# Hybrid layer: mLSTM, differential attention, cross attention and output projection

A Trainium2 kernel in Tile, and a series of changes to it. Each change is traced through the code, then its result is given.

The kernel normalises `x` and `mem`, transposes them on PE into `hT` and `mT`, and projects them with weights that `split_w` divides into a `hi` and a `lo` part, so that each product is three matmuls. Cross attention, differential attention and the mLSTM branch write their results to `Y` in DRAM, and `product_steps` multiplies them by `w_out`. The large SBUF tiles come from one pool whose tags have fixed slot counts (16 "h", 8 "w", 14 "qk", 4 "vd", 4 "p", 2 "pT", 5 "g"), and PSUM has tags "pj", "o" and "s" with two slots each. The framework adds the waits that tracked reads and writes of a tile need, and a slot is reused only after the last access to the tile that held it. Up to `order.close()`, PE runs its instructions in the order of the code.

## The inputs

The reference program's inputs, by name, type and shape:

~~~text
x: float32 [1, 1024, 1024]
mem: float32 [1, 256, 1024]
norm_g: float32 [1, 1024]
w_in: float32 [1, 1024, 4608]
conv_w: float32 [1, 4, 512]
conv_b: float32 [1, 512]
wq_m: float32 [1, 4, 128, 128]
wk_m: float32 [1, 4, 128, 128]
wv_m: float32 [1, 4, 128, 128]
w_if: float32 [1, 1536, 8]
b_if: float32 [1, 8]
mnorm_g: float32 [1, 512]
skip_m: float32 [1, 512]
lam_q1: float32 [1, 64]
lam_k1: float32 [1, 64]
lam_q2: float32 [1, 64]
lam_k2: float32 [1, 64]
dnorm_g: float32 [1, 512]
mem_norm_g: float32 [1, 1024]
w_mem_kv: float32 [1, 1024, 1024]
w_out: float32 [1, 1536, 1024]
final_g: float32 [1024]
~~~

## The kernel

This version passes the check below. Parts that the changes do not touch are left out, as marked.

~~~python
from contextlib import ExitStack
import concourse.bass as bass
import concourse.tile as tile
from concourse import mybir
from concourse.masks import make_identity
from concourse._compat import with_exitstack
F32 = mybir.dt.float32
F32R = mybir.dt.float32r
BF16 = mybir.dt.bfloat16
AF = mybir.ActivationFunctionType
ALU = mybir.AluOpType
AX = mybir.AxisListType
P = 128
S = 1024
D = 1024
NB = 8
H = 4
EPS = 1e-6
NEG = -1.0e30
LAM_INIT = 0.2
CS = float(P) ** -0.5
POOL_LO = ("wkm0", "wvm01", "wvm11")
BUFS = {"h": 16, "w": 8, "g": 5, "qk": 14, "vd": 4, "p": 4, "pT": 2}
WIDE = ("qk",)
C_XM, C_OM, C_ZM, C_QD, C_KD, C_VD, C_ZD, C_QC, C_ZC = [512 * i for i in range(9)]
@with_exitstack
def hybrid_layer(ctx: ExitStack, tc: tile.TileContext, x, mem, norm_g, w_in, conv_w, conv_b, wq_m, wk_m,
                 wv_m, w_if, b_if, mnorm_g, skip_m, lam_q1, lam_k1, lam_q2, lam_k2, dnorm_g, mem_norm_g,
                 w_mem_kv, w_out, final_g, out):
    nc = tc.nc
    act, dve, pool, pe = nc.scalar, nc.vector, nc.gpsimd, nc.tensor
    load = nc.sync.dma_start
    store = nc.sync.dma_start
    x, mem, w_in, w_mem_kv, w_out, out = x[0], mem[0], w_in[0], w_mem_kv[0], w_out[0], out[0]
    cst = ctx.enter_context(tc.tile_pool(name="cst", bufs=1))
    sm = ctx.enter_context(tc.tile_pool(name="sm", bufs=3))
    ps = ctx.enter_context(tc.tile_pool(name="ps", bufs=2, space=bass.MemoryType.PSUM))
    dr = ctx.enter_context(tc.tile_pool(name="dr", bufs=1, space=bass.MemoryType.DRAM))
    big = ctx.enter_context(tc.tile_pool(name="big", bufs=1))
    def slot(tag, name, dt=F32, n=1024):
        tile_ = big.tile([P, max(n, 1032) if tag in WIDE else n], dt, tag=tag, bufs=BUFS[tag], name=name)
        return tile_[:, :n] if tag in WIDE else tile_
    def half(name):
        return slot("g", name, n=512)
    def pj(name):
        return ps.tile([P, 512], F32, tag="pj", name=name)
    def po(name):
        return ps.tile([P, 512], F32, tag="o", name=name)
    def pbig(name):
        return ps.tile([P, 1024], F32, tag="s", name=name)
    act.preload_act_table_set("natural_log_exp_and_others")
    ident = cst.tile([P, P], F32, name="ident")
    make_identity(nc, ident)
    identb = cst.tile([P, P], BF16, name="identb")
    dve.tensor_copy(out=identb, in_=ident)
    maskb = cst.tile([P, P], BF16, name="maskb")
    dve.memset(maskb, 0.0)
    pool.affine_select(out=maskb, in_=maskb, pattern=[[-1, P]], compare_op=ALU.is_ge, fill=NEG, base=0,
                       channel_multiplier=1)
    mhalf = cst.tile([P, 8], F32, name="mhalf")
    dve.memset(mhalf, -0.5)
    def rsqrt_mean(dst, ssq, n, width, tag):
        t = sm.tile([P, 8], F32, tag="rs", name=f"rs_{tag}")
        dve.tensor_scalar(out=t[:, :width], in0=ssq, scalar1=1.0 / n, scalar2=EPS, op0=ALU.mult, op1=ALU.add)
        pool.tensor_tensor(out=dst, in0=t[:, :width], in1=mhalf[:, :width], op=ALU.pow)
    def split(dst_hi, dst_lo, src):
        act.activation(dst_hi, src, AF.Copy)
        dve.tensor_tensor(out=dst_lo, in0=src, in1=dst_hi.bitcast(F32), op=ALU.subtract)
    def split_w(hi, lo, raw, lo_eng=None):
        pool.tensor_scalar(out=hi, in0=raw, scalar1=1.0, scalar2=0.0, op0=ALU.mult, op1=ALU.add)
        (lo_eng or dve).tensor_tensor(out=lo, in0=raw, in1=hi.bitcast(F32), op=ALU.subtract)
    def sigmoid(dst, src, tmp):
        act.activation(tmp, src, AF.Exp, scale=-1.0)
        act.activation(tmp, tmp, AF.Ln, bias=1.0)
        act.activation(dst, tmp, AF.Exp, scale=-1.0)
    stream, raws = [], {}
    def plan_w(src, c0, tag, wide=False, wtag="w", rtag="w"):
        v = src.rearrange("(k p) c -> p k c", p=P)
        for g in range(2 if wide else 1):
            ap = v[:, 4 * g:4 * g + 4, c0:c0 + 256] if wide else v[:, :, c0:c0 + P]
            stream.append((f"{tag}{g}" if wide else tag, ap, 4 if wide else 8, wtag, rtag))
    for h in range(H):
        plan_w(w_mem_kv, h * P, f"wkm{h}", rtag="h")
    for cg in range(2):
        plan_w(w_mem_kv, 512 + 256 * cg, f"wvm{cg}", True, "qk" if cg == 0 else "w", "h")
    for h in range(H):
        plan_w(w_in, C_QC + h * P, f"wqc{h}")
        plan_w(w_in, C_ZC + h * P, f"wzc{h}")
    for h in range(H):
        plan_w(w_in, C_XM + h * P, f"wxm{h}")
    for cg in range(2):
        plan_w(w_in, C_OM + 256 * cg, f"wom{cg}", True)
    for h in range(H):
        plan_w(w_in, C_ZM + h * P, f"wzm{h}")
    for cg in range(2):
        plan_w(w_in, C_VD + 256 * cg, f"wvd{cg}", True)
    for n_, h in (("q", 0), ("k", 0), ("q", 1), ("k", 1), ("z", 0), ("q", 2), ("k", 2), ("z", 1), ("q", 3), ("k", 3), ("z", 2),
                  ("z", 3)):
        plan_w(w_in, {"q": C_QD, "k": C_KD, "z": C_ZD}[n_] + h * P, f"w{n_}d{h}")
    def fetch_w(n):
        while len(raws) < min(n, len(stream)):
            tag, ap, kk, _, rtag = stream[len(raws)]
            raw = raws[tag] = slot(rtag, f"{tag}r")
            load(out=raw.rearrange("p (k c) -> p k c", k=kk), in_=ap)
    def load_w(tag):
        i = [e[0] for e in stream].index(tag)
        fetch_w(i + 1 + {"wzc0": 1, "wqc1": 1, "wzc1": 0}.get(tag, 2))
        kk, wtag = stream[i][2:4]
        hi, lo = [slot(wtag, f"{tag}{part}", F32R) for part in range(2)]
        split_w(hi, lo, raws[tag], pool if tag in POOL_LO else None)
        return [v.rearrange("p (k c) -> p k c", k=kk) for v in (hi, lo)]
    def load_w256(tag):
        return [load_w(f"{tag}{g}") for g in range(2)]
    def hT_ap(t, k, part, c0, n):
        return hT[t, k // 2, part][:, k % 2, c0:c0 + n]
    def proj_T_steps(w, t, tag):
        acc = pj(tag)
        n = 0
        for k in range(8):
            for wp, hp in ((0, 0), (0, 1), (1, 0)):
                pe.matmul(acc, lhsT=w[wp][:, k, :], rhs=hT_ap(t, k, hp, 0, 512), start=n == 0, stop=n == 23)
                n += 1
                yield
        return acc
    def run(steps):
        while True:
            try:
                next(steps)
            except StopIteration as e:
                return e.value
    def proj_T(w, t, tag):
        return run(proj_T_steps(w, t, tag))
    def proj_N(w2, b, tag):
        acc = pj(tag)[:, :256]
        n = 0
        for k in range(8):
            for hp, wp in ((0, 0), (0, 1), (1, 0)):
                pe.matmul(acc, lhsT=hT_ap(b // 4, k, hp, (b % 4) * P, P), rhs=w2[k // 4][wp][:, k % 4, :],
                          start=n == 0, stop=n == 23)
                n += 1
        return acc
    Y = dr.tile([NB, P, 12, P], F32, name="Yd")
    def store_y(kt, t, ap):
        store(out=Y[4 * t:4 * t + 4, :, kt, :].rearrange("b p s -> p b s"),
              in_=ap.rearrange("p (b s) -> p b s", b=4))
    def norm_load(src, b, tag):
        xt = slot("p", f"{tag}x{b}")
        load(out=xt, in_=src[b * P:(b + 1) * P, :])
        return xt
    def norm_mul(xt, b, gbc, tag):
        xn = slot("pT", f"{tag}n{b}")
        ssq = sm.tile([P, 1], F32, tag="ssq", name=f"{tag}ssq{b}")
        act.activation(xn, xt, AF.Square, accum_out=ssq)
        rstd = sm.tile([P, 1], F32, tag="rstd", name=f"{tag}rstd{b}")
        rsqrt_mean(rstd, ssq, D, 1, f"{tag}{b}")
        dve.scalar_tensor_tensor(out=xn, in0=xt, scalar=rstd, in1=gbc, op0=ALU.mult, op1=ALU.mult)
        return xn
    def norm_turn(xn, b, tag, sink, pt=None):
        pt = pbig(f"{tag}pt{b}") if pt is None else pt
        for k in range(8):
            pe.transpose(out=pt[:, k * P:(k + 1) * P], in_=xn[:, k * P:(k + 1) * P], identity=ident)
        for k0, kk, dhi, dlo in sink(b):
            split(dhi, dlo, pt[:, k0 * P:(k0 + kk) * P].rearrange("p (k t) -> p k t", k=kk))
    def busy(pt, n):
        for _ in range(n):
            pe.matmul(pt[:, :512], lhsT=identb, rhs=identb.unsqueeze(1).broadcast_to([P, 4, P]), start=True, stop=True)
    mT = [[slot("vd", f"mT{g}{part}", F32R).rearrange("p (k m) -> p k m", k=4) for part in range(2)]
          for g in range(2)]
    def m_sink(b):
        return [[4 * g, 4] + [mT[g][part][:, :, b * P:(b + 1) * P] for part in range(2)] for g in range(2)]
    def x_sink(b):
        c = slice((b % 4) * P, (b % 4 + 1) * P)
        return [[2 * kp, 2] + [hT[b // 4, kp, part][:, :, c] for part in range(2)] for kp in range(4)]
    mgbc = slot("qk", "mgbc")
    gbc = slot("qk", "gbc")
    xt_ = {}
    order = ExitStack()
    order.enter_context(tc.manual_schedule(engines={mybir.EngineType.PE}))
    mx = [norm_load(mem, 0, "m")]
    load(out=mgbc, in_=mem_norm_g[0].partition_broadcast(P))
    mx.append(norm_load(mem, 1, "m"))
    fetch_w(2)
    load(out=gbc, in_=norm_g[0].partition_broadcast(P))
    xt_[0] = norm_load(x, 0, "x")
    fetch_w(4)
    xt_[1] = norm_load(x, 1, "x")
    fetch_w(6)
    xt_[2] = norm_load(x, 2, "x")
    fetch_w(8)
    xt_[3] = norm_load(x, 3, "x")
    mp_ = pbig("mpt0")
    busy(mp_, 16)
    with tc.manual_schedule(engines={mybir.EngineType.Activation, mybir.EngineType.DVE}):
        mn_ = [norm_mul(mx[b], b, mgbc, "m") for b in range(2)]
        norm_turn(mn_[0], 0, "m", m_sink, mp_)
        mp1 = pbig("mpt1")
        busy(mp1, 8)
        norm_turn(mn_[1], 1, "m", m_sink, mp1)
    kmh = slot("qk", "kmh", F32R).rearrange("p (h m) -> p h m", h=H)
    kml = slot("qk", "kml", F32R).rearrange("p (h m) -> p h m", h=H)
    vm = slot("qk", "vm").rearrange("p (b c) -> p b c", b=2)
    def km_head(h):
        w = load_w(f"wkm{h}")
        acc = pj(f"km{h}")
        if h == 0:
            busy(acc, 6)
        acc = acc[:, :256]
        n = 0
        for k in range(8):
            for wp, mp_ in ((0, 0), (0, 1), (1, 0)):
                pe.matmul(acc, lhsT=w[wp][:, k, :], rhs=mT[k // 4][mp_][:, k % 4, :], start=n == 0, stop=n == 23)
                n += 1
        split(kmh[:, h, :], kml[:, h, :], acc)
    def vm_cols(cg):
        w2 = load_w256(f"wvm{cg}")
        for b in range(2):
            acc = pj(f"vm{cg}{b}")[:, :256]
            n = 0
            for k in range(8):
                for mp_, wp in ((0, 0), (0, 1), (1, 0)):
                    pe.matmul(acc, lhsT=mT[k // 4][mp_][:, k % 4, b * P:(b + 1) * P],
                              rhs=w2[k // 4][wp][:, k % 4, :], start=n == 0, stop=n == 23)
                    n += 1
            act.activation(vm[:, b, cg * 256:(cg + 1) * 256], acc, AF.Copy)
    wcomb = cst.tile([P, 64], F32, name="wcomb")
    wqk = []
    def gate_weights():
        wif = half("wif")[:, :96].rearrange("p (g c) -> p g c", g=12)
        load(out=wif, in_=w_if[0].rearrange("(g p) c -> p g c", p=P))
        wsrc, wt = slot("p", "wsrc"), slot("pT", "wt")
        pc = po("wcp")
        both = slot("qk", "wqk", F32R)
        wqk.extend(both[:, i * 512:i * 512 + 512].rearrange("p (h e) -> p h e", h=H) for i in range(2))
        for g, src in enumerate((wq_m, wk_m, wv_m)):
            half_ = slice((g % 2) * 512, (g % 2) * 512 + 512)
            raw, wT = wsrc[:, half_], wt[:, half_]
            load(out=raw.rearrange("p (h e) -> p h e", h=H), in_=src[0].rearrange("h d e -> d h e"))
            pt = po(f"wtp{g}")
            for h in range(H):
                pe.transpose(out=pt[:, h * P:(h + 1) * P], in_=raw[:, h * P:(h + 1) * P], identity=ident)
            act.activation(wT, pt, AF.Copy)
            if g == 1:
                for h in range(H):
                    for i in range(2):
                        pe.matmul(pc[:, h * 8:h * 8 + 8], lhsT=wt[:, i * 512 + h * P:i * 512 + (h + 1) * P],
                                  rhs=wif[:, 4 * i + h, :], start=i == 0, stop=i == 1)
                pq = po("wqkp")
                for h in range(H):
                    pe.matmul(pq[:, h * P:(h + 1) * P], lhsT=wt[:, h * P:(h + 1) * P],
                              rhs=wt[:, 512 + h * P:512 + (h + 1) * P], start=True, stop=True)
                act.activation(raw, pq, AF.Copy, scale=CS)
                split(both[:, :512], both[:, 512:], raw)
        for h in range(H):
            pe.matmul(pc[:, 32 + h * 8:40 + h * 8], lhsT=wt[:, h * P:(h + 1) * P], rhs=wif[:, 8 + h, :], start=True,
                      stop=True)
        dve.tensor_copy(out=wcomb, in_=pc[:, :64])
    qc, szc = {}, {}
    wc_ = {}
    def cross_weights(h):
        qc[h] = slot("qk", f"qch{h}", F32R), slot("qk", f"qcl{h}", F32R)
        szc[h] = slot("qk", f"szc{h}", n=1032)[:, :1024]
        wc_[h] = load_w(f"wqc{h}"), load_w(f"wzc{h}")
    def cross_proj(h, t):
        (qh, ql), sz = qc[h], szc[h]
        c = slice(t * 512, t * 512 + 512)
        split(qh[:, c], ql[:, c], proj_T(wc_[h][0], t, f"qc{h}{t}"))
        acc = proj_T(wc_[h][1], t, f"zc{h}{t}")
        sigmoid(sz[:, c], acc, sz[:, c])
        dve.tensor_tensor(out=sz[:, c], in0=acc, in1=sz[:, c], op=ALU.mult)
    def cross_core(h, t):
        (qh, ql), sz = qc[h], szc[h]
        sc = pbig(f"sc{h}{t}").rearrange("p (b m) -> p b m", b=4)
        for b in range(4):
            tok = slice((4 * t + b) * P, (4 * t + b + 1) * P)
            for n, (a_, b_) in enumerate(((qh, kmh), (qh, kml), (ql, kmh))):
                pe.matmul(sc[:, b, :], lhsT=a_[:, tok], rhs=b_[:, h, :], start=n == 0, stop=n == 2)
        nb = sm.tile([P, 4], F32, tag="cnb", name=f"cnb{h}{t}")
        dve.tensor_reduce(out=nb, in_=sc, op=ALU.max, axis=AX.X)
        dve.tensor_scalar(out=nb, in0=nb, scalar1=-CS, scalar2=None, op0=ALU.mult)
        pr = slot("p", f"cp{h}{t}").rearrange("p (b m) -> p b m", b=4)
        sums = sm.tile([P, 4], F32, tag="csum", name=f"csum{h}{t}")
        for b in range(4):
            act.activation(pr[:, b, :], sc[:, b, :], AF.Exp, scale=CS, bias=nb[:, b:b + 1],
                           accum_out=sums[:, b:b + 1])
        dve.reciprocal(out=sums, in_=sums)
        for b in range(4):
            pool.tensor_scalar(out=pr[:, b, :], in0=pr[:, b, :], scalar1=sums[:, b:b + 1], scalar2=0.0,
                               op0=ALU.mult, op1=ALU.add)
        pT = [slot(t_, f"cpT{t_}{h}{t}", F32R).rearrange("p (m s) -> p m s", m=2) for t_ in ("p", "pT")]
        for m in range(2):
            pt = po(f"cpt{h}{t}{m}")
            for b in range(4):
                pe.transpose(out=pt[:, b * P:(b + 1) * P], in_=pr[:, b, m * P:(m + 1) * P], identity=ident)
            split(pT[0][:, m, :], pT[1][:, m, :], pt)
        acc = po(f"oc{h}{t}")
        for m in range(2):
            for n, (a_, b_) in enumerate(((vmh, 0), (vml, 0), (vmh, 1))):
                pe.matmul(acc, lhsT=a_[:, m, h * P:(h + 1) * P], rhs=pT[b_][:, m, :], start=m == 0 and n == 0,
                          stop=m == 1 and n == 2)
        c = slice(t * 512, t * 512 + 512)
        dve.tensor_tensor(out=sz[:, c], in0=acc, in1=sz[:, c], op=ALU.mult)
        store_y(4 + h, t, sz[:, c])
    hT = {}
    def hT_slots(t):
        for kp in range(4):
            for part in range(2):
                hT[t, kp, part] = slot("h", f"hT{t}{kp}{part}", F32R).rearrange("p (k t) -> p k t", k=2)
    hT_slots(0)
    def x_block(b):
        if 4 <= b + 3 < NB:
            xt_[b + 3] = norm_load(x, b + 3, "x")
        norm_turn(norm_mul(xt_[b], b, gbc, "x"), b, "x", x_sink)
    km_head(0)
    km_head(1)
    x_block(0)
    km_head(2)
    x_block(1)
    km_head(3)
    x_block(2)
    vm_cols(0)
    x_block(3)
    vm_cols(1)
    hT_slots(1)
    cross_weights(0)
    x_block(4)
    x_block(5)
    cross_proj(0, 0)
    x_block(6)
    x_block(7)
    cross_proj(0, 1)
    order.close()
    cross_weights(1)
    cross_proj(1, 0)
    vmh = slot("qk", "vmh", F32R).rearrange("p (b c) -> p b c", b=2)
    vml = slot("qk", "vml", F32R).rearrange("p (b c) -> p b c", b=2)
    split_w(vmh, vml, vm, pool)
    vrow = half("vrow")[0:32, :P]
    for i, v in enumerate((mnorm_g[0], skip_m[0], conv_b[0], *(conv_w[0][k] for k in range(4)), dnorm_g[0])):
        load(out=vrow[4 * i:4 * i + 4, :], in_=v.rearrange("(h p) -> h p", p=P))
    pv_ = po("vcols")
    pe.transpose(out=pv_[:, :32], in_=vrow, identity=ident[0:32, 0:32])
    vcol = cst.tile([P, 8, H], F32, name="vcol")
    dve.tensor_copy(out=vcol, in_=pv_[:, :32].rearrange("p (i h) -> p i h", i=8))
    mn, sk, cb, cw, dnc = vcol[:, 0], vcol[:, 1], vcol[:, 2], vcol[:, 3:7], vcol[:, 7]
    bif = cst.tile([P, 8], F32, name="bif")
    load(out=bif, in_=b_if[0].partition_broadcast(P))
    dve.tensor_scalar(out=dnc, in0=dnc, scalar1=1.0 - LAM_INIT, scalar2=None, op0=ALU.mult)
    lamt = slot("p", "lamt")
    lamv = lamt[:, :256].rearrange("p (i e) -> p i e", i=4)
    for i, v in enumerate((lam_q1, lam_k1, lam_q2, lam_k2)):
        load(out=lamv[:, i, :], in_=v[0].partition_broadcast(P))
    nlam = cst.tile([P, 1], F32, name="nlam")
    lt = lamt[:, 256:384].rearrange("p (i e) -> p i e", i=2)
    ls = cst.tile([P, 2], F32, name="ls")
    for i in range(2):
        dve.tensor_tensor(out=lt[:, i, :], in0=lamv[:, 2 * i, :], in1=lamv[:, 2 * i + 1, :], op=ALU.mult)
    dve.tensor_reduce(out=ls, in_=lt, op=ALU.add, axis=AX.X)
    act.activation(ls, ls, AF.Exp)
    dve.tensor_tensor(out=nlam, in0=ls[:, 1:2], in1=ls[:, 0:1], op=ALU.subtract)
    dve.tensor_scalar(out=nlam, in0=nlam, scalar1=LAM_INIT, scalar2=None, op0=ALU.subtract)
    gate_weights()
    cross_proj(1, 1)
    for h in range(H):
        if h > 1:
            cross_weights(h)
            for t in range(2):
                cross_proj(h, t)
        for t in range(2):
            cross_core(h, t)
    lo64, hi64 = slice(0, 64), slice(64, 128)
    QA, KA, KB, od_, ssq_, zg = {}, {}, {}, {}, {}, {}
    wd_ = {}
    def diff_w(tag):
        if tag not in wd_:
            wd_[tag] = load_w(tag)
        return wd_[tag]
    DW = ["wqd0", "wkd0", "wqd1", "wkd1", "wzd0", "wqd2", "wkd2", "wzd1", "wqd3", "wkd3", "wzd2", "wzd3"]
    def diff_w2(tag):
        w = diff_w(tag)
        i = DW.index(tag) + 1
        if i < len(DW):
            diff_w(DW[i])
        return w
    def proj_steps(h):
        w = diff_w2(f"wqd{h}")
        q = QA[h] = [slot("qk", f"QA{h}{m}", F32R) for m in range(2)]
        for t in range(2):
            c = slice(t * 512, t * 512 + 512)
            acc = yield from proj_T_steps(w, t, f"qd{h}{t}")
            for m, src, oth in ((0, lo64, hi64), (1, hi64, lo64)):
                act.activation(q[m][src, c], acc[src], AF.Copy, scale=0.125)
                dve.scalar_tensor_tensor(out=q[m][oth, c], in0=acc[src], scalar=0.125, in1=q[m][src, c].bitcast(F32),
                                         op0=ALU.mult, op1=ALU.subtract)
        w = diff_w2(f"wkd{h}")
        ka = KA[h] = [slot("qk", f"KA{h}{m}", F32R) for m in range(2)]
        kb = KB[h] = [slot("qk", f"KB{h}{m}", F32R) for m in range(2)]
        for t in range(2):
            c = slice(t * 512, t * 512 + 512)
            acc = yield from proj_T_steps(w, t, f"kd{h}{t}")
            for m, src, oth in ((0, lo64, hi64), (1, hi64, lo64)):
                for dst in (src, oth):
                    act.activation(ka[m][dst, c], acc[src], AF.Copy)
                for dst in (src, oth):
                    dve.tensor_tensor(out=kb[m][dst, c], in0=acc[src], in1=ka[m][src, c].bitcast(F32),
                                      op=ALU.subtract)
    def z_steps(h):
        w = diff_w2(f"wzd{h}")
        for t in (1, 0):
            acc = yield from proj_T_steps(w, t, f"zd{h}{t}")
            sg = zg[h, t] = half(f"szd{h}{t}")
            sigmoid(sg, acc, sg)
            dve.scalar_tensor_tensor(out=sg, in0=acc, scalar=dnc[:, h:h + 1], in1=sg, op0=ALU.mult, op1=ALU.mult)
    bk = {}
    def scores(h, j, m):
        if h not in od_:
            od_[h] = slot("qk", f"od{h}", n=1032)[:, :1024].rearrange("p (b c) -> p b c", b=NB)
            ssq_[h] = sm.tile([P, NB], F32, tag="dssq", name=f"dssq{h}")
        n = (j + 1) * P
        if m == 0:
            bk[h, j] = [sm.tile([P, 2], F32, tag=tg, name=f"{tg}{h}{j}") for tg in ("dnb", "dsum")] + [[]]
        nb, sums, pp = bk[h, j][:3]
        sc = pbig(f"ds{h}{j}{m}")
        lhs = QA[h][m][:, j * P:(j + 1) * P]
        for c0 in range(0, n, 512):
            w_ = min(512, n - c0)
            last = c0 + w_ == n
            pe.matmul(sc[:, c0:c0 + w_], lhsT=lhs, rhs=KA[h][m][:, c0:c0 + w_], start=True, stop=False)
            pe.matmul(sc[:, c0:c0 + w_], lhsT=lhs, rhs=KB[h][m][:, c0:c0 + w_], start=False, stop=not last)
            if last:
                pe.matmul(sc[:, n - P:n], lhsT=identb, rhs=maskb, start=False, stop=True)
        dve.tensor_reduce(out=nb[:, m:m + 1], in_=sc[:, :n], op=ALU.max, axis=AX.X, negate=True)
        p_ = slot("p", f"dp{h}{j}{m}")
        act.activation(p_[:, :n], sc[:, :n], AF.Exp, bias=nb[:, m:m + 1], accum_out=sums[:, m:m + 1])
        pp.append(p_)
        if m:
            rec = sm.tile([P, 3], F32, tag="drec", name=f"drec{h}{j}")
            bk[h, j].append(rec)
            dve.reciprocal(out=rec[:, :2], in_=sums)
            dve.scalar_tensor_tensor(out=rec[:, 2:3], in0=rec[:, 1:2], scalar=nlam, in1=sums[:, 0:1], op0=ALU.mult,
                                     op1=ALU.mult)
            dve.scalar_tensor_tensor(out=pp[0][:, :n], in0=pp[1][:, :n], scalar=rec[:, 2:3], in1=pp[0][:, :n],
                                     op0=ALU.mult, op1=ALU.add)
    def turn(h, j):
        pp = bk[h, j][2]
        pT = slot("pT", f"dpT{h}{j}")
        bk[h, j].append(pT)
        for g in range(0, j + 1, 4):
# ... lines 448 to 451 left out
            if g:
                dve.tensor_copy(out=pT[:, g * P:(g + cnt) * P], in_=pt[:, :cnt * P])
            else:
                act.activation(pT[:, g * P:(g + cnt) * P], pt[:, :cnt * P], AF.Copy)
    def values(h, j):
        rec, pT = bk[h, j][3:]
        od, ssq = od_[h], ssq_[h]
        acc = po(f"dov{h}{j}")[:, :P]
        for i in range(j + 1):
            pe.matmul(acc, lhsT=pT[:, i * P:(i + 1) * P], rhs=vd[h][:, i, :], start=i == 0, stop=i == j)
        dve.tensor_scalar(out=od[:, j, :], in0=acc, scalar1=rec[:, 0:1], scalar2=None, op0=ALU.mult)
        sq = sm.tile([P, P], F32, tag="dsq", name=f"dsq{h}{j}", bufs=2)
        act.activation(sq, acc, AF.Square, scale=rec[:, 0:1], accum_out=ssq[:, j:j + 1])
    def diff_norm(h, ts):
        od = od_[h]
        b0, b1 = 4 * ts[0], 4 * ts[-1] + 4
        rstd = sm.tile([P, NB], F32, tag="drstd", name=f"drstd{h}{b0}")
        rsqrt_mean(rstd[:, b0:b1], ssq_[h][:, b0:b1], P, b1 - b0, f"d{h}{b0}")
        for j in range(b0, b1):
            pool.tensor_scalar(out=od[:, j, :], in0=od[:, j, :], scalar1=rstd[:, j:j + 1], scalar2=0.0,
                               op0=ALU.mult, op1=ALU.add)
    def diff_out(h, ts):
        for t in ts:
            sg = zg[h, t]
            pt = po(f"dot{h}{t}")
            for i in range(4):
                pe.transpose(out=pt[:, i * P:(i + 1) * P], in_=od_[h][:, 4 * t + i, :], identity=ident)
            dve.tensor_tensor(out=sg, in0=pt, in1=sg, op=ALU.mult)
            store_y(8 + h, t, sg)
    def vd_block(cg, b, w2):
        acc = proj_N(w2, b, f"vd{cg}{b}")
        act.activation(vd[2 * cg][:, b, :], acc[:, :P], AF.Copy)
        dve.tensor_copy(out=vd[2 * cg + 1][:, b, :], in_=acc[:, P:])
    SOd = [dr.tile([P, 512], F32, name=f"SOd{b}") for b in range(NB)]
    def om_cols(cg):
        w2 = load_w256(f"wom{cg}")
        for b in range(NB):
            acc = proj_N(w2, b, f"om{cg}{b}")
            so = half(f"so{cg}{b}")[:, :256]
            sigmoid(so, acc, so)
            store(out=SOd[b][:, cg * 256:(cg + 1) * 256], in_=so)
# ... lines 493 to 499 left out
    SG = half("SG").rearrange("p (b k c) -> p b k c", b=NB, k=8)
    def mlstm_weights():
        pool.tensor_scalar(out=wkc[:, :, :P], in0=ident.unsqueeze(1).broadcast_to([P, H, P]), scalar1=1.0, scalar2=0.0,
                           op0=ALU.mult, op1=ALU.add)
        load(out=wvc[:, :, :P], in_=wv_m[0].rearrange("h d e -> d h e"))
        for i, dst in enumerate((wkc, wvc)):
            pool.tensor_scalar(out=dst[:, :, P:], in0=wcomb[:, 32 * i:32 * i + 32].rearrange("p (h c) -> p h c", h=H),
                               scalar1=1.0, scalar2=0.0, op0=ALU.mult, op1=ALU.add)
    QKd = dr.tile([NB, P, 2, H, P], F32, name="QKd")
    KVd = dr.tile([NB, P, 1032], F32, name="KVd")
    SZd = [dr.tile([4, P, 512], F32, name=f"SZd{t}") for t in range(2)]
# ... lines 511 to 523 left out
    def qk_head(h):
        xh, xl = slot("qk", f"xh{h}", F32R), slot("qk", f"xl{h}", F32R)
        split(xh, xl, xcv[h])
        store(out=QKd[:, :, 1, h, :].rearrange("b p s -> p b s"), in_=xcv[h].rearrange("p (b s) -> p b s", b=NB))
        tmp = slot("qk", f"qkt{h}")
        for t in range(2):
            c = slice(t * 512, t * 512 + 512)
            acc = po(f"qk{h}{t}")
            for n, (a_, b_) in enumerate(((0, xh), (0, xl), (1, xh))):
                pe.matmul(acc, lhsT=wqk[a_][:, h, :], rhs=b_[:, c], start=n == 0, stop=n == 2)
            act.activation(tmp[:, c], acc, AF.Copy)
        store(out=QKd[:, :, 0, h, :].rearrange("b p s -> p b s"), in_=tmp.rearrange("p (b s) -> p b s", b=NB))
# ... lines 536 to 555 left out
    RBd = dr.tile([NB, 2, H, P], F32, name="RBd")
    DCd = dr.tile([H, NB], F32, name="DCd")
    dec = cst.tile([P, H, NB], F32, name="dec")
    colA = cst.tile([P, NB, H], F32, name="colA")
    colW = cst.tile([P, NB, H], F32, name="colW")
    colE = cst.tile([P, NB, H], F32, name="colE")
    def gates():
        G = cst.tile([P, NB, 8], F32, name="G")
        dve.tensor_reduce(out=G, in_=SG.rearrange("p b k c -> p b c k"), op=ALU.add, axis=AX.X)
        dve.tensor_tensor(out=G, in0=G, in1=bif.unsqueeze(1).broadcast_to([P, NB, 8]), op=ALU.add)
        LF = cst.tile([P, NB, H], F32, name="LF")
        L2 = cst.tile([P, NB, H], F32, name="L2")
# ... lines 568 to 591 left out
        mp = cst.tile([H, NB], F32, name="mp")
# ... lines 593 to 599 left out
        decr = cst.tile([H, NB], F32, name="decr")
# ... lines 601 to 625 left out
    def zm_head(h):
        w = load_w(f"wzm{h}")
        for t in range(2):
            acc = proj_T(w, t, f"zm{h}{t}")
            sg = half(f"szm{h}{t}")
            sigmoid(sg, acc, sg)
            dve.tensor_tensor(out=sg, in0=acc, in1=sg, op=ALU.mult)
            store(out=SZd[t][:, :, h * P:(h + 1) * P].rearrange("b p s -> p b s"),
                  in_=sg.rearrange("p (b s) -> p b s", b=4))
# ... lines 635 to 638 left out
    def chunk_load(c):
        kv = slot("qk", f"kvc{c}", n=1032)
        load(out=kv, in_=KVd[c])
        t1 = slot("qk", f"t1{c}")
        load(out=t1, in_=QKd[c].rearrange("p g h s -> p (g h s)"))
        rbc = slot("qk", f"rbc{c}")
        load(out=rbc, in_=RBd[c].rearrange("g h s -> (g h s)").partition_broadcast(P))
        cl_[c] = kv, t1, rbc
    def out_load(c):
        soz = so_[c] = slot("qk", f"soz{c}")
        load(out=soz[:, :512], in_=SOd[c])
        load(out=soz[:, 512:], in_=SZd[c // 4][c % 4])
# ... lines 651 to 671 left out
    def chunk_b(c):
# ... lines 673 to 694 left out
        r = sm.tile([P, 2, 2], F32, tag="mr", name=f"mr{c}")
# ... lines 696 to 703 left out
    def chunk_out(c):
# ... lines 705 to 708 left out
        mv = sm.tile([P, H, 2], F32, tag="mv", name=f"mv{c}")
        st = sm.tile([P, H, 6], F32, tag="bst", name=f"bst{c}")
# ... lines 711 to 714 left out
        rst = sm.tile([P, H], F32, tag="mrs", name=f"mrs{c}")
        dve.tensor_scalar(out=rst, in0=mv[:, :, 1], scalar1=EPS, scalar2=None, op0=ALU.add)
        pool.tensor_tensor(out=rst, in0=rst, in1=mhalf[:, :H], op=ALU.pow)
        for h in range(H):
            dve.tensor_scalar(out=hs(u, h), in0=hs(u, h), scalar1=mv[:, h, 0:1], scalar2=rst[:, h:h + 1], op0=ALU.subtract,
                              op1=ALU.mult)
        pt = po(f"mt{c}")
        for h in range(H):
            pe.transpose(out=hs(pt, h), in_=hs(u, h), identity=ident)
        for h in range(H):
            dve.scalar_tensor_tensor(out=hs(ym, h), in0=hs(pt, h), scalar=mn[:, h:h + 1], in1=hs(ym, h),
                                     op0=ALU.mult, op1=ALU.add)
        dve.tensor_tensor(out=ym, in0=ym, in1=soz[:, 512:], op=ALU.mult)
        store(out=Y[c, :, 0:4, :], in_=ym.rearrange("p (h s) -> p h s", h=H))
    wo, wor_ = {}, {}
    KORD = (4, 5, 0, 1, 2, 3)
    CORD = (4, 5, 6, 7, 0, 1, 2, 3)
    WO = [(kp, nh) for kp in KORD for nh in range(2)]
    def fetch_wo(n):
        wov = w_out.rearrange("(k p) c -> p k c", p=P)
        while len(wor_) < min(n, len(WO)):
            kp, nh = WO[len(wor_)]
            raw = wor_[kp, nh] = slot("vd" if len(wor_) % 5 < 3 else "qk", f"wor{kp}{nh}")
            load(out=raw.rearrange("p (k c) -> p k c", k=2),
                 in_=wov[:, 2 * kp:2 * kp + 2, nh * 512:(nh + 1) * 512])
    def split_wo(kps):
        for kp in kps:
            for nh in range(2):
                i = WO.index((kp, nh))
                fetch_wo(i + 5)
                hi, lo = wo[kp, nh] = [slot("w" if kp > 3 else "h", f"wo{kp}{nh}{part}", F32R) for part in range(2)]
                raw = wor_[kp, nh]
                if i < 6 and i % 2 == 0:
                    pool.tensor_scalar(out=hi, in0=raw, scalar1=1.0, scalar2=0.0, op0=ALU.mult, op1=ALU.add)
                else:
                    act.activation(hi, raw, AF.Copy)
                (pool if i < 6 else dve).tensor_tensor(out=lo, in0=raw, in1=hi.bitcast(F32), op=ALU.subtract)
    yp_, yd_, xr_, accs_ = {}, {}, {}, {}
    def y_load(c, rtag="p"):
        yr = slot(rtag, f"yr{c}")
        load(out=yr, in_=Y[c, :, 0:8, :].rearrange("p k s -> p (k s)"))
        yh, yl = yp_[c] = slot("qk", f"yh{c}", F32R), slot("qk", f"yl{c}", F32R)
        split(yh, yl, yr)
    def yd_load(c):
        yr = slot("p", f"ydr{c}")[:, :512]
        load(out=yr, in_=Y[c, :, 8:12, :].rearrange("p k s -> p (k s)"))
        yd = yd_[c] = slot("pT", f"yd{c}", F32R)
        split(yd[:, :512], yd[:, 512:], yr)
        xr = xr_[c] = slot("qk", f"xr{c}")
        load(out=xr, in_=x[c * P:(c + 1) * P, :])
    def product_steps(c, nh, kps, c0=0, n_=512, acc=None):
        if c == CORD[1] and (c, 0) not in accs_:
            two = pbig(f"op{c}")
            accs_[c, 0], accs_[c, 1] = two[:, :512], two[:, 512:]
        elif (c, nh) not in accs_:
            accs_[c, nh] = pj(f"op{c}{nh}")
        acc = accs_[c, nh] if acc is None else acc
        for kp in kps:
            for k in (2 * kp, 2 * kp + 1):
                if 4 <= k < 8:
                    yp = [hs(yd_[c], k - 4), hs(yd_[c], k - 4, 512)]
                else:
                    yp = [hs(y_, k if k < 4 else k - 4) for y_ in yp_[c]]
                o = (k % 2) * 512 + c0
                for n, (a_, b_) in enumerate(((0, 0), (0, 1), (1, 0))):
                    pe.matmul(acc[:, c0:c0 + n_], lhsT=yp[a_], rhs=wo[kp, nh][b_][:, o:o + n_],
                              start=k == 2 * KORD[0] and n == 0, stop=k == 2 * KORD[-1] + 1 and n == 2)
                    yield
    def products(*a):
        run(product_steps(*a))
    def out_block(c, kps=KORD):
        xr = xr_[c]
        fs = sm.tile([P, 2], F32, tag="fssq", name=f"fssq{c}")
        fr = sm.tile([P, 1], F32, tag="rstd", name=f"frstd{c}")
        if c == CORD[-1]:
            xg = slot("qk", f"xg{c}")
            fs3 = sm.tile([P, 4], F32, tag="fssq3", name="fssq3", bufs=1)
            last = po("oplast")
            for i, (nh, c0, n_) in enumerate(((0, 0, 512), (1, 0, 256), (1, 256, 256))):
                products(c, nh, KORD, c0, n_, last if i == 2 else None)
                acc = (last if i == 2 else accs_[c, nh])[:, c0:c0 + n_]
# ... lines 796 to 842 left out
    MM = 0.232
# ... lines 844 to 846 left out
    def fill(n):
        while n > 0 and todo:
            try:
                next(todo[0])
                n -= 1
            except StopIteration:
                todo.pop(0)
        return n
# ... lines 855 to 869 left out
    def stage(blocks, n_mm, after=None):
        span = n_mm * MM + sum(block_us(j) for _, j in blocks)
        done, used = 0.0, 0
        for i, (h, j) in enumerate(blocks):
            want = max(0, round(((i + 1) * span / len(blocks) - done - block_us(j)) / MM))
            want = min(want, n_mm - used)
            step((h, j), want)
            used += want
            done += want * MM + block_us(j)
            if after:
                after(i)
    def tail(h):
        def f(i):
            if i == 1 and h:
                diff_norm(h - 1, (0, 1))
            if i == 3 and h:
                diff_out(h - 1, (0, 1))
        return f
    JS = (0, 7, 1, 6, 2, 5, 3, 4)
    for h in range(H - 1):
        todo += [proj_steps(h + 1), z_steps(h)]
        stage([(h, j) for j in JS], 144, tail(h))
        fill(1000)
    c0 = CORD[0]
    y_load(c0, "qk")
    todo.append(z_steps(3))
    stage([(3, j) for j in (7, 6, 5)], 48)
    fill(1000)
    diff_norm(2, (0, 1))
    split_wo(KORD[:2])
    split_wo(KORD[2:4])
    diff_out(2, (0, 1))
    todo += [product_steps(c0, nh, KORD[:2]) for nh in range(2)]
    stage([(3, 4)], 16)
    stage([(3, 3), (3, 2)], 32)
    diff_norm(3, (1,))
    split_wo(KORD[4:])
    todo += [product_steps(c0, nh, KORD[2:4]) for nh in range(2)]
    stage([(3, 1)], 12)
    diff_out(3, (1,))
    stage([(3, 0)], 12)
    c1 = CORD[1]
    y_load(c1)
    yd_load(c0)
    todo += [product_steps(c1, nh, KORD[:4]) for nh in range(2)]
    step(None, 12)
    step(None, 12)
    diff_norm(3, (0,))
    fill(1000)
    yd_load(c1)
    fg = slot("qk", "fg")
    load(out=fg, in_=final_g.partition_broadcast(P))
    for i, c in enumerate(CORD):
        if 0 < i < NB - 1:
            y_load(CORD[i + 1])
            yd_load(CORD[i + 1])
        out_block(c, KORD if i > 1 else KORD[4:])
        if i == 0:
            diff_out(3, (0,))
_INS = ['x', 'mem', 'norm_g', 'w_in', 'conv_w', 'conv_b', 'wq_m', 'wk_m', 'wv_m', 'w_if', 'b_if', 'mnorm_g', 'skip_m',
        'lam_q1', 'lam_k1', 'lam_q2', 'lam_k2', 'dnorm_g', 'mem_norm_g', 'w_mem_kv', 'w_out', 'final_g']
_OUTS = [((1, 1024, 1024), 'float32')]
def kernel(**inputs):
    import numpy as _np
    import concourse.bacc as _bacc
    import concourse.tile as _tile
    from concourse import mybir as _mybir
    from concourse.bass_utils import run_bass_kernel_spmd as _run
    nc = _bacc.Bacc("TRN2", target_bir_lowering=False, num_devices=1)
    arrays, args = {}, []
    for name in _INS:
        a = _np.ascontiguousarray(inputs[name])
        arrays[f"in_{name}_dram"] = a
        args.append(nc.dram_tensor(f"in_{name}_dram", a.shape, _mybir.dt.from_np(a.dtype), kind="ExternalInput").ap())
    for i, (shape, dtype) in enumerate(_OUTS):
        dt = _mybir.dt.from_np(_np.dtype(dtype))
        args.append(nc.dram_tensor(f"out_{i}_dram", shape, dt, kind="ExternalOutput").ap())
    with _tile.TileContext(nc, schedule_with_timeline_sim=True) as tc:
        hybrid_layer(tc, *args)
    r = _run(nc, [arrays], core_ids=[0])
# ... lines 950 to 952 left out
~~~

## The check

Each version is built for the chip and then run in the instruction-level simulator with its race detector on. The run must end, and the outputs must be finite and agree with the reference within bounds. A version can fail by a data race (a PSUM bank conflict among them), a semaphore race, a deadlock, NaN or inf, wrong values, a read of memory that it has not written, or a refusal by the build. The simulator fills memory that was never written with NaN and refuses most reads of bytes that still belong to an earlier tile. Tile gives a tile its slot at its first write; tiles of one tag take their slots in the order in which the code first writes them, while other ready work may be reordered; a deadlock over slots is found when the kernel is built.

## Change 1, to the kernel above

~~~diff
--- before.py
+++ after.py
@@ -19,7 +19,7 @@
 NEG = -1.0e30
 LAM_INIT = 0.2
 CS = float(P) ** -0.5
-POOL_LO = ("wkm0", "wvm01", "wvm11")
+POOL_LO = ("wkm0", "wkm1")
 BUFS = {"h": 16, "w": 8, "g": 5, "qk": 14, "vd": 4, "p": 4, "pT": 2}
 WIDE = ("qk",)
 C_XM, C_OM, C_ZM, C_QD, C_KD, C_VD, C_ZD, C_QC, C_ZC = [512 * i for i in range(9)]
@@ -82,7 +82,7 @@
     for h in range(H):
         plan_w(w_mem_kv, h * P, f"wkm{h}", rtag="h")
     for cg in range(2):
-        plan_w(w_mem_kv, 512 + 256 * cg, f"wvm{cg}", True, "qk" if cg == 0 else "w", "h")
+        plan_w(w_mem_kv, 512 + 256 * cg, f"wvm{cg}", True, "qk", "h")
     for h in range(H):
         plan_w(w_in, C_QC + h * P, f"wqc{h}")
         plan_w(w_in, C_ZC + h * P, f"wzc{h}")
@@ -179,32 +179,28 @@
     mx = [norm_load(mem, 0, "m")]
     load(out=mgbc, in_=mem_norm_g[0].partition_broadcast(P))
     mx.append(norm_load(mem, 1, "m"))
+    grow, ones = slot("h", "grow")[0:1], half("ones")[0:1, :P]
+    nc.scalar.dma_start(out=grow, in_=norm_g)
+    dve.memset(ones, 1.0)
     fetch_w(2)
-    load(out=gbc, in_=norm_g[0].partition_broadcast(P))
     xt_[0] = norm_load(x, 0, "x")
     fetch_w(4)
     xt_[1] = norm_load(x, 1, "x")
-    fetch_w(6)
-    xt_[2] = norm_load(x, 2, "x")
     fetch_w(8)
-    xt_[3] = norm_load(x, 3, "x")
     mp_ = pbig("mpt0")
     busy(mp_, 16)
-    with tc.manual_schedule(engines={mybir.EngineType.Activation, mybir.EngineType.DVE}):
-        mn_ = [norm_mul(mx[b], b, mgbc, "m") for b in range(2)]
-        norm_turn(mn_[0], 0, "m", m_sink, mp_)
-        mp1 = pbig("mpt1")
-        busy(mp1, 8)
-        norm_turn(mn_[1], 1, "m", m_sink, mp1)
+    norm_turn(norm_mul(mx[0], 0, mgbc, "m"), 0, "m", m_sink, mp_)
+    gp = [pj(f"gp{i}") for i in range(2)]
+    for i in range(2):
+        pe.matmul(gp[i], lhsT=ones, rhs=grow[:, i * 512:(i + 1) * 512], start=True, stop=True)
+        act.activation(gbc[:, i * 512:(i + 1) * 512], gp[i], AF.Copy)
+    norm_turn(norm_mul(mx[1], 1, mgbc, "m"), 1, "m", m_sink)
     kmh = slot("qk", "kmh", F32R).rearrange("p (h m) -> p h m", h=H)
     kml = slot("qk", "kml", F32R).rearrange("p (h m) -> p h m", h=H)
     vm = slot("qk", "vm").rearrange("p (b c) -> p b c", b=2)
     def km_head(h):
         w = load_w(f"wkm{h}")
-        acc = pj(f"km{h}")
-        if h == 0:
-            busy(acc, 6)
-        acc = acc[:, :256]
+        acc = pj(f"km{h}")[:, :256]
         n = 0
         for k in range(8):
             for wp, mp_ in ((0, 0), (0, 1), (1, 0)):
@@ -307,8 +303,8 @@
                 hT[t, kp, part] = slot("h", f"hT{t}{kp}{part}", F32R).rearrange("p (k t) -> p k t", k=2)
     hT_slots(0)
     def x_block(b):
-        if 4 <= b + 3 < NB:
-            xt_[b + 3] = norm_load(x, b + 3, "x")
+        if b not in xt_:
+            xt_[b] = norm_load(x, b, "x")
         norm_turn(norm_mul(xt_[b], b, gbc, "x"), b, "x", x_sink)
     km_head(0)
     km_head(1)
~~~

The change loads `norm_g` as one row and spreads it into `gbc` with two matmuls against `ones`, drops the Activation and DVE fixed order, fetches fewer `x` blocks early, and retags the `wvm1` splits. Two things are to be checked: whether `gbc` holds the full row on all partitions before an `x_block` reads it, and whether tags "h" and "qk" free slots in PE's fixed order.

`grow` is row 0 of an "h" tile, filled by `nc.scalar.dma_start(out=grow, in_=norm_g)`, and `ones` is one row of 128 values set by `dve.memset(ones, 1.0)`. Each `gp` matmul contracts over that single partition, so all 128 output partitions receive 1.0 times `grow`. Two Copy activations write columns 0-511 and 512-1023 of `gbc`. `norm_mul` reads `gbc` as `in1`, a tracked read that follows both writes.

Tag "h" takes `grow`, 8 raws and the 8 `hT` tiles of `x_block(0)`: 17 tiles for 16 slots. The last reader of `grow` is the second `gp` matmul, ahead of every `x_block` in PE's order, so the 17th tile is served. `x_block(4)` adds 8, when the raws have been read by the splits for `km_head` and `vm_cols`.

Tag "qk" takes `mgbc`, `gbc`, `kmh`, `kml`, four `wvm0` splits, `vm` and four `wvm1` splits: 13 of 14. `cross_weights(0)` adds three, served by the free slot, `mgbc` and the `wvm0` splits, whose readers come earlier.

Verdict: it passes the check.

Result: the version passed the check.

## Change 2, on top of change 1

~~~diff
--- before.py
+++ after.py
@@ -419,11 +419,9 @@
         lhs = QA[h][m][:, j * P:(j + 1) * P]
         for c0 in range(0, n, 512):
             w_ = min(512, n - c0)
-            last = c0 + w_ == n
             pe.matmul(sc[:, c0:c0 + w_], lhsT=lhs, rhs=KA[h][m][:, c0:c0 + w_], start=True, stop=False)
-            pe.matmul(sc[:, c0:c0 + w_], lhsT=lhs, rhs=KB[h][m][:, c0:c0 + w_], start=False, stop=not last)
-            if last:
-                pe.matmul(sc[:, n - P:n], lhsT=identb, rhs=maskb, start=False, stop=True)
+            pe.matmul(sc[:, c0:c0 + w_], lhsT=lhs, rhs=KB[h][m][:, c0:c0 + w_], start=False, stop=True)
+        dve.tensor_tensor(out=sc[:, n - P:n], in0=sc[:, n - P:n], in1=maskb, op=ALU.add)
         dve.tensor_reduce(out=nb[:, m:m + 1], in_=sc[:, :n], op=ALU.max, axis=AX.X, negate=True)
         p_ = slot("p", f"dp{h}{j}{m}")
         act.activation(p_[:, :n], sc[:, :n], AF.Exp, bias=nb[:, m:m + 1], accum_out=sums[:, m:m + 1])
~~~

The change replaces the PE matmul that accumulates `maskb` onto the last block of `sc` with a DVE add done in place in PSUM. Two things are to be checked: whether the add has legal operands and puts `maskb` on the same block in the same orientation, and whether it runs after the `KB` matmuls and before the maximum and the exponential read `sc`.

`sc` is an fp32 PSUM tile and `maskb` a bf16 SBUF tile, so the add has one tensor input from PSUM and a 4-byte output there. The Trainium skill's page "PSUM — Partial Sum Buffer" allows VectorE exactly that. Input and output are the same elements. The removed matmul computed `identb` transposed times `maskb`, which is `maskb`. Its rows are partitions, as the queries of `QA[h][m][:, j * P:(j + 1) * P]` are in `sc`, and columns `n - P` to `n - 1` are the keys of block j. The same block therefore gets the same mask.

Each chunk of at most 512 columns lies in one bank with its own group, opened by `KA` and now closed by `KB` with `stop=True`. The add reads and writes bytes that the last `KB` matmul wrote, so it waits for PE. `dve.tensor_reduce` reads what the add wrote; the framework tracks that dependency on the same engine too. The exponential reads `sc` and `nb`, hence follows both. Maximum and exponential see masked scores.

Verdict: it passes the check.

Result: the version passed the check.

## Change 3, on top of change 1

~~~diff
--- before.py
+++ after.py
@@ -744,7 +744,7 @@
                     pool.tensor_scalar(out=hi, in0=raw, scalar1=1.0, scalar2=0.0, op0=ALU.mult, op1=ALU.add)
                 else:
                     act.activation(hi, raw, AF.Copy)
-                (pool if i < 6 else dve).tensor_tensor(out=lo, in0=raw, in1=hi.bitcast(F32), op=ALU.subtract)
+                (dve if i in (6, 7) else pool).tensor_tensor(out=lo, in0=raw, in1=hi.bitcast(F32), op=ALU.subtract)
     yp_, yd_, xr_, accs_ = {}, {}, {}, {}
     def y_load(c, rtag="p"):
         yr = slot(rtag, f"yr{c}")
~~~

The change moves the `lo` subtraction in `split_wo` for entries 8 to 11 of `WO` from DVE to Pool, leaving entries 6 and 7 on DVE. Two things are to be checked: whether Pool's order, with the `diff_norm` work around these subtractions, lets the "h", "vd" and "qk" slots be freed, and whether each `lo` tile is complete and equally rounded before `product_steps` reads it.

Entries 8 to 11 of `WO` are kp 2 and 3. Each subtraction reads its raw and a `hi` made on Act. Their 8 tiles are half of the 16 "h" tiles for kp 0 to 3, and the `hT` reads of `z_steps(3)` are issued by `fill(1000)` before any `split_wo`. Raws 8 and 9 are on "qk", 10 and 11 on "vd"; each is released by its own subtraction. `diff_norm(3, (1,))` before and `diff_norm(3, (0,))` after read `od_[3]` and `ssq_[3]`, which `values` writes without any `wo` tile. The `product_steps` queued until then use kp 4, 5, 0 and 1. So no Pool work up to there depends on these four results.

One instruction writes all 1024 columns of a `lo`, and the matmuls that read `wo[kp, nh][b_]` wait for it. All operands are in SBUF, which Pool reaches. The Trainium skill's page "GPSIMD Engine Reference" gives its ordinary elementwise path as fp32, matching VectorE's fp32 arithmetic, and entries 0 to 5 already use the same Pool instruction with the same F32R output.

Verdict: it passes the check.

Result: the version passed the check.

## Change 4, on top of change 1

~~~diff
--- before.py
+++ after.py
@@ -319,14 +319,13 @@
     hT_slots(1)
     cross_weights(0)
     x_block(4)
+    cross_proj(0, 0)
     x_block(5)
-    cross_proj(0, 0)
+    cross_weights(1)
     x_block(6)
+    cross_proj(1, 0)
     x_block(7)
-    cross_proj(0, 1)
     order.close()
-    cross_weights(1)
-    cross_proj(1, 0)
     vmh = slot("qk", "vmh", F32R).rearrange("p (b c) -> p b c", b=2)
     vml = slot("qk", "vml", F32R).rearrange("p (b c) -> p b c", b=2)
     split_w(vmh, vml, vm, pool)
~~~

The change interleaves `cross_proj(0, 0)`, `cross_weights(1)` and `cross_proj(1, 0)` with the later `x_block` calls inside the fixed PE order and removes the call `cross_proj(0, 1)`. Two things are to be checked: whether the "w" and "qk" slots for `cross_weights(1)` come free within that order, and whether both halves of `qc[0]` and `szc[0]` are written before `cross_core` reads them.

`cross_weights(0)` puts four splits on "w", read by `cross_proj(0, 0)`, which now stands ahead of `cross_weights(1)`. Two raws and four splits of head 1 make 10 tiles for 8 slots, and the first four are released once those projections have run. On "qk", `gbc`, `kmh`, `kml`, `vm` and three tiles each for heads 0 and 1 make 10 of 14. `cross_proj(1, 0)` reads `hT` of t = 0, complete since `x_block(3)`. The slots suffice.

`cross_proj(h, t)` writes columns `t * 512` to `t * 512 + 511` of `qh`, `ql` and `sz`. From `cross_weights(0)` to the head loop the calls are now (0, 0), (1, 0) and (1, 1); the loop itself projects only under `if h > 1`. Columns 512-1023 of head 0 lost their writer.

The loop still calls `cross_core(0, 1)`. With b = 0, `tok` is columns 512-639, and the first matmul takes `lhsT=a_[:, tok]` from `qh`, never written there. `ql` and `szc[0]` have the same hole but are read later. On a chip, leftover bytes would enter the scores.

Verdict: it reads memory that it has not written, or goes out of bounds.

Result: the version read memory that it had not written, or went out of bounds.

~~~text
RuntimeError: Attempt to read data for sbuf tensor qch0_558 (id: 94) accessed memory that's uninitialized
~~~

## Change 5, on top of change 1

~~~diff
--- before.py
+++ after.py
@@ -297,11 +297,10 @@
         dve.tensor_tensor(out=sz[:, c], in0=acc, in1=sz[:, c], op=ALU.mult)
         store_y(4 + h, t, sz[:, c])
     hT = {}
-    def hT_slots(t):
+    for t in range(2):
         for kp in range(4):
             for part in range(2):
                 hT[t, kp, part] = slot("h", f"hT{t}{kp}{part}", F32R).rearrange("p (k t) -> p k t", k=2)
-    hT_slots(0)
     def x_block(b):
         if b not in xt_:
             xt_[b] = norm_load(x, b, "x")
@@ -316,17 +315,15 @@
     vm_cols(0)
     x_block(3)
     vm_cols(1)
-    hT_slots(1)
     cross_weights(0)
     x_block(4)
+    cross_proj(0, 0)
     x_block(5)
-    cross_proj(0, 0)
+    cross_weights(1)
     x_block(6)
+    cross_proj(1, 0)
     x_block(7)
-    cross_proj(0, 1)
     order.close()
-    cross_weights(1)
-    cross_proj(1, 0)
     vmh = slot("qk", "vmh", F32R).rearrange("p (b c) -> p b c", b=2)
     vml = slot("qk", "vml", F32R).rearrange("p (b c) -> p b c", b=2)
     split_w(vmh, vml, vm, pool)
@@ -355,6 +352,7 @@
     dve.tensor_tensor(out=nlam, in0=ls[:, 1:2], in1=ls[:, 0:1], op=ALU.subtract)
     dve.tensor_scalar(out=nlam, in0=nlam, scalar1=LAM_INIT, scalar2=None, op0=ALU.subtract)
     gate_weights()
+    cross_proj(0, 1)
     cross_proj(1, 1)
     for h in range(H):
         if h > 1:
~~~

The change declares all `hT` tiles at once, interleaves `cross_weights(1)` and `cross_proj(1, 0)` with the later `x_block` calls, and puts `cross_proj(0, 1)` after `gate_weights()`. Two things are to be checked: whether the 16 "h" slots serve both halves of `hT` beside `grow` and the raw weights, and whether the 8 "w" slots hold `wc_[0]` while `wc_[1]` is split.

A tile gets its slot at its first write, so declaring 16 `hT` tiles at once requests nothing. `x_block(0)` first writes 8 of them and `x_block(4)` the other 8. By then `grow` has been read by the `gp` matmuls and the raws by the splits of `km_head` and `vm_cols`. Tag "h" holds, 16 for 16.

On "w", the four splits of `wc_[0]` now have their last reader in `cross_proj(0, 1)`, after `gate_weights()`. The raws of `wqc1` and `wzc1` and both splits of `wqc1` join them: 8 held. The `wqc1` raw then ends, and the `hi` of `wzc1` takes its slot: 8 again. The `lo` of `wzc1` needs a ninth, and the `wzc1` raw ends only with that same subtraction.

A slot of `wc_[0]` needs `cross_proj(0, 1)`, which reads `hT` of t = 1, including the columns of `x_block(7)`. Its transposes stand behind `cross_proj(1, 0)` in PE's fixed order. The `zc` projection there reads the missing `lo` in its third matmul. The circle is closed.

Verdict: it deadlocks.

Result: the version deadlocked.

~~~text
DeadlockException: Deadlock detected!
Tile wzc11_691 (needed by I-693, InstTensorTensor from kernel.py::71) is waiting for a slot of tag 'w' of pool 'big' (bufs=8); all of that tag's slots are held by wqc00_563, wqc01_564, wqc10_686, wqc11_687, wzc00_567, wzc01_568, wzc10_690, wzc1r_684.
If the tiles on a line above must be live at the same time, raise bufs= for their tag or give some of them another tag.
  line 941, in kernel: with _tile.TileContext(nc, schedule_with_timeline_sim=True) as tc:
~~~

## Change 6, on top of change 1

~~~diff
--- before.py
+++ after.py
@@ -80,9 +80,9 @@
             ap = v[:, 4 * g:4 * g + 4, c0:c0 + 256] if wide else v[:, :, c0:c0 + P]
             stream.append((f"{tag}{g}" if wide else tag, ap, 4 if wide else 8, wtag, rtag))
     for h in range(H):
-        plan_w(w_mem_kv, h * P, f"wkm{h}", rtag="h")
+        plan_w(w_mem_kv, h * P, f"wkm{h}")
     for cg in range(2):
-        plan_w(w_mem_kv, 512 + 256 * cg, f"wvm{cg}", True, "qk", "h")
+        plan_w(w_mem_kv, 512 + 256 * cg, f"wvm{cg}", True, "qk")
     for h in range(H):
         plan_w(w_in, C_QC + h * P, f"wqc{h}")
         plan_w(w_in, C_ZC + h * P, f"wzc{h}")
~~~

The change moves the raw tiles of the `wkm` and `wvm` weights from tag "h" to tag "w". Two things are to be checked: whether tag "h", now holding only `grow` and the `hT` tiles in this phase, gives each `hT` tile a slot before its first write, and whether the 8 "w" slots hold the raws of `fetch_w(8)` together with the `hi` and `lo` tiles of `load_w`.

`grow` takes the first "h" slot, and its last reader is the second `gp` matmul, ahead of `km_head(0)` in PE's order. Then come 8 `hT` tiles first written in `x_block(0)` and 8 in `x_block(4)`. With the slot of `grow` returned, 16 tiles fit 16 slots, so this tag holds.

`fetch_w(2)`, `fetch_w(4)` and `fetch_w(8)` stand before `km_head(0)` and load four `wkm` raws and four `wvm` raws, now all on "w": 8 of 8 held. `load_w("wkm0")` then needs a "w" slot for `hi`. A `wkm` raw is released only after its own `hi` and `lo` are made, and both need "w" slots.

The `wvm` raws split into "qk" tiles, but `kmh` and `kml` are first written ahead of those. `split(kmh[:, h, :], kml[:, h, :], acc)` writes them from the matmuls of `km_head(0)`, which read the missing `hi`. So no raw is released. The transposes of `x_block(0)` sit behind `km_head(0)` too, so "pT" and then "p" fill up, and the build finds a deadlock.

Verdict: it deadlocks.

Result: the version deadlocked.

~~~text
DeadlockException: Deadlock detected!
Tile wkm00_198 (needed by I-200, InstTensorScalarPtr from kernel.py::70) is waiting for a slot of tag 'w' of pool 'big' (bufs=8); all of that tag's slots are held by wkm0r_102, wkm1r_104, wkm2r_108, wkm3r_110, wvm00r_114, wvm01r_116, wvm10r_118, wvm11r_120.
Tile xx6_681 (needed by I-682, InstDMACopy from kernel.py::148) is waiting for a slot of tag 'p' of pool 'big' (bufs=4); all of that tag's slots are held by xx2_372, xx3_459, xx4_571, xx5_598.
Tile xn2_374 (needed by I-376, InstActivation from kernel.py::153) is waiting for a slot of tag 'pT' of pool 'big' (bufs=2); all of that tag's slots are held by xn0_260, xn1_316.
If the tiles on a line above must be live at the same time, raise bufs= for their tag or give some of them another tag.
[cut]
~~~
